# A change to a kernel

A Trainium2 kernel in raw Bass. Each change is traced through the code before it is run; then its result is given, and at the end why.

## The inputs

From the reference program:

~~~python
D_MODEL = 1024
BATCH = 1
SEQ = 256
DEPTH = 2
DEC_BATCH = 8
DEC_SEQ = 8
PAST_LEN = 2048
PAGE_SIZE = 128
A_HEADS = 8
A_HEAD_DIM = 64
A_WIDTH = A_HEADS * A_HEAD_DIM
DECAY_LORA = 64
AAA_LORA = 64
GATE_LORA = 128
A_PROJ = 3 * A_WIDTH + DECAY_LORA + AAA_LORA + GATE_LORA
B_BLOCKS = 8
B_WIDTH = 512
B_BLOCK = B_WIDTH // B_BLOCKS
CONV_W = 4
LRU_C = 8.0
C_HEADS = 4
C_KDIM = 128
C_VDIM = 128
C_KWIDTH = C_HEADS * C_KDIM
C_WIDTH = C_HEADS * C_VDIM
CHUNK = 64
N_IN = A_PROJ + 2 * B_WIDTH + 2 * C_KWIDTH + 2 * C_WIDTH + 3 * D_MODEL
D_FF = 2816
RMS_EPS = 1e-6
GN_EPS = 64e-5
kernel_name = 'hybrid_rwkv7_rglru_hgrn2_decode_step'
~~~

The reference program's inputs, by name, type and shape:

~~~text
x_prompt: float32 [1, 256, 1024]
x_sample: float32 [8, 8, 1024]
state_rwkv: float32 [2, 8, 8, 64, 64]
state_shift: float32 [2, 8, 1792]
state_lru: float32 [2, 8, 512]
state_conv: float32 [2, 8, 3, 512]
state_hgrn: float32 [2, 8, 4, 128, 128]
ffn1_pre_g: float32 [2, 1024]
ffn1_post_g: float32 [2, 1024]
ffn1_wg: float32 [2, 1024, 2816]
ffn1_wu: float32 [2, 1024, 2816]
ffn1_wd: float32 [2, 2816, 1024]
mix_pre_g: float32 [2, 1024]
mix_post_g: float32 [2, 1024]
w_in: float32 [2, 1024, 7936]
rwkv_mu: float32 [2, 1792]
rwkv_w0: float32 [2, 512]
rwkv_w2: float32 [2, 64, 512]
rwkv_a0: float32 [2, 512]
rwkv_a2: float32 [2, 64, 512]
rwkv_g2: float32 [2, 128, 512]
rwkv_k_k: float32 [2, 512]
rwkv_k_a: float32 [2, 512]
rwkv_r_k: float32 [2, 8, 64]
rwkv_ln_g: float32 [2, 512]
rwkv_ln_b: float32 [2, 512]
lru_conv_w: float32 [2, 4, 512]
lru_conv_b: float32 [2, 512]
lru_wa: float32 [2, 8, 64, 64]
lru_ba: float32 [2, 512]
lru_wx: float32 [2, 8, 64, 64]
lru_bx: float32 [2, 512]
lru_lam: float32 [2, 512]
hgrn_lb_logits: float32 [2, 512]
hgrn_norm_g: float32 [2, 512]
proj_a: float32 [2, 512, 1024]
proj_b: float32 [2, 512, 1024]
proj_c: float32 [2, 512, 1024]
w_out: float32 [2, 1024, 1024]
ffn2_pre_g: float32 [2, 1024]
ffn2_post_g: float32 [2, 1024]
ffn2_wg: float32 [2, 1024, 2816]
ffn2_wu: float32 [2, 1024, 2816]
ffn2_wd: float32 [2, 2816, 1024]
~~~

## The kernel

This version passes the check below. Parts that the changes do not touch are left out, as marked.

~~~python
from contextlib import ExitStack
import numpy as np
import concourse.bass as bass
from concourse import mybir
F32 = mybir.dt.float32
F32R = mybir.dt.float32r
U32 = mybir.dt.uint32
ALU = mybir.AluOpType
ACT = mybir.ActivationFunctionType
AX = mybir.AxisListType
P = 128
D = 1024
KD = D // P
L = 2
TP = 256
NB = 8
# ... lines 17 to 23 left out
BLK = 2048
# ... lines 25 to 27 left out
B_F1, B_A, B_B, B_C, B_G0, B_G1, B_PROJ, B_OUT, B_F2, NBLK = 0, 34, 42, 46, 54, 58, 66, 72, 76, 110
# ... lines 29 to 37 left out
NTURN = 2 * (B_G0 - B_B)
NLOAD = (NBLK - (B_G0 - B_B)) // 2
# ... lines 40 to 94 left out
def trunk(nc, xT, wstream, smallw, params, logits, consts, st_shift, st_rwkv, st_lru, st_conv, st_hgrn,
          yT, o_shift, o_rwkv, o_lru, o_conv, o_hgrn):
    ctx = ExitStack()
    with ctx:
# ... lines 99 to 107 left out
        split_store = nc.dram_tensor("split_store", (L * NTURN, P, 1024), F32).ap()
# ... lines 109 to 119 left out
        u, ulo = shared("u", KD, T, views=[("ulo", (KD * T,))])
# ... lines 121 to 146 left out
        ss2, wss = shared("ss2", 2, NB, CH, views=[("wss", (1024,))])
        ss, ssn = ss2[:, 0], ss2[:, 1]
        hs2, wha = shared("hs2", 2, NB, P, views=[("wha", (BLK,))])
        hs, hsn = hs2[:, 0], hs2[:, 1]
        shift_in = sb("shift_in", 14, NB)
        shift_out = sb("shift_out", 14, NB + 1)
        lru_in = sb("lru_in", 4, NB)
        lru_out = sb("lru_out", 4, NB + 1)
        conv_in = sb("conv_in", 4, NB, 3)
        conv_out = sb("conv_out", 4, NB + 1, 3)
        spc = sb("spc", 6, 4)
        ov, hfh, hfl, *whi, ovr = shared("ov", 64, T, views=[("hfh", (KF, T)), ("hfl", (KF, T)), ("whi0", (BLK,)), ("whi1", (BLK,))],
                                         whole=[("ovr", (64, T))])
        gs, h32 = ov[:, 60:62, :], ov[:, 62:64, :]
        gate, pbc, oa, lo = ov[:, 0:24, :], ov[:, 24:48, :], ov[:, 48:52, :], ov[:, 52:64, :]
        ob, oc = pbc[:, 0:4, :], pbc[:, 8:12, :]
        pa = gate[:, 0:14, :]
        logd, cum, cumm, kk0, kp, bb, gam, igam, gamm = (gate[:, 14 + i, :] for i in range(9))
        gate_in = gate[:, 23, :]
        xs, dd = pair[:, 0:3, :], pair[:, 3:6, :]
        kksq, rkr, nrm = (dd[:, i, :] for i in range(3))
        sqf = sq[:, :, :].rearrange("p a t -> p (a t)")
        hof = ho[:, :, :].rearrange("p a t -> p (a t)")
        def chunks(v):
            return v.rearrange("p (c s) -> p c s", c=NCH)
        abq = sqf.rearrange("p (c k s) -> p c k s", c=NCH, k=4)
        ao = [chunks(hof[:, 640 * i:640 * (i + 1)]) for i in range(2)]
        tinv, tinvt = chunks(hof[:, 1280:1920]), chunks(hof[:, 1920:2560])
        y_, ysq = (zs[:, :, :].rearrange("p c s -> p (c s)")[:, i * T:(i + 1) * T] for i in range(2))
        dev, sd = (ktok[:, :, :].rearrange("p c s -> p (c s)")[:, i * T:(i + 1) * T] for i in range(2))
        rsd = btok[:, :, :].rearrange("p c s -> p (c s)")[:, 0:T]
        def streams(v):
            return v.rearrange("p (b v) -> p b v", b=NB)
        ub = streams(zs[:, :, :].rearrange("p c s -> p (c s)")[:, 0:512])
        vb, tmpb = streams(hof[:, 0:512]), streams(hof[:, 640:1152])
        hq, hf, hk = xs[:, 0, :], xs[:, 1, :], xs[:, 2, :]
        pre, suf, gzs = dd[:, 0, :], dd[:, 1, :], dd[:, 2, :]
        qp, ks, att, sgq, sgf, sgz, osb, osq = (ho[:, i, :] for i in range(8))
        qps = qp, zs[:, :, :].rearrange("p c s -> p (c s)")[:, T:2 * T]
        kss = ks, ktok[:, :, :].rearrange("p c s -> p (c s)")[:, T:2 * T]
        vt3 = sqf[:, 0:384].rearrange("p (c v) -> p c v", c=3)
        kt3 = sqf[:, 384:768].rearrange("p (c v) -> p c v", c=3)
        hvb = streams(sqf[:, 768:1792])
        hst = sqf[:, 1792:2048].rearrange("p (b v) -> p b v", b=2)
        hv = ktok[:, :, :].rearrange("p c s -> p (c s)")[:, 0:T]
        hrt = zs[:, :, :].rearrange("p c s -> p (c s)")[:, 0:T]
        hrs = btok[:, :, :].rearrange("p c s -> p (c s)")[:, 0:T]
        XPW = 3 + TP + NB * (3 + TS)
        xp = pair[:, :, :].rearrange("p a t -> p (a t)")[:, 0:4 * XPW].rearrange("p (k n) -> p k n", k=4)
        xc, lr, li, la = gate[:, 8:12, :], sq[:, 4:8, :], ho[:, 0:4, :], ho[:, 4:8, :]
        lth, lb_, lge = lo[:, 0:4, :], lo[:, 4:8, :], lo[:, 8:12, :]
        merged = pbc[:, 12:20, :]
        wpc, wlt = (ovr[:, a:b, :].rearrange("p a t -> p (a t)") for a, b in ((24, 48), (60, 64)))
        branch_hi = [ovr[:, 52:56, :], ovr[:, 56:60, :], uh[:, 0:4, :]]
        branch_lo = [ovr[:, 48:52, :], ovr[:, 24:28, :], ovr[:, 32:36, :]]
        merged_hi, merged_lo = ovr[:, 24:32, :], ovr[:, 36:44, :]
        rooms = {"WA0": wha[:, 0:1024], "WA1": wha[:, 1024:2048], "WB0": whb[:, 0:1024], "WB1": whb[:, 1024:2048],
                 "U0": ulo[:, 0:1024], "U1": ulo[:, 1024:2048], "LO": wlt[:, 0:1024], "SS": wss[:, :],
                 "H0": whi[0][:, 0:1024], "H1": whi[0][:, 1024:2048]}
        for i in range(6):
            rooms[f"P{i}"] = wpc[:, 1024 * i:1024 * i + 1024]
        uflat = u[:, :, :].rearrange("p a t -> p (a t)")
        pre_raw, pre_low, pre_high = ([v[:, 1024 * h:1024 * h + 1024] for h in range(2)] for v in (uflat, ulo, wha))
        nl = [wha[:, T * k:T * k + T] for k in range(6)] + [ovr[:, 0, :], ovr[:, 4, :]]
        def full_half(h):
            j, c = half_block(h)
            if h < H_A:
                return raw[j % 2][:, 0:KD * P].rearrange("p (k n) -> p k n", k=KD)
            if H_PROJ <= h < H_OUT:
                return raw[j % 2][:, :].rearrange("p (k n) -> p k n", k=4)[:, :, 256 * c:256 * c + 256]
            return raw[j % 2][:, :].rearrange("p (k n) -> p k n", k=KD)[:, :, P * c:P * c + P]
        def split_half(h):
            return [rooms[r].rearrange("p (k n) -> p k n", k=4 if H_PROJ <= h < H_OUT else KD) for r in HOMES[h]]
        dps = ctx.enter_context(nc.psum_tensor("dps", [P, 4, 512], F32))
        mx = ctx.enter_context(nc.psum_tensor("mx", [P, 4, 512], F32))
        mx01 = mx[:, 0:2, :].rearrange("p b n -> p (b n)")
        mx23 = mx[:, 2:4, :].rearrange("p b n -> p (b n)")
        names = """ones_loaded const_loaded lg_loaded prm_loaded prm_ready sw_loaded shift_loaded lru_loaded ss_loaded hs_loaded
        block_done full_done half_done half_hi half_lo branch_hi branch_lo merged_hi merged_lo x_new x_first uh_first u_first sq_ready sq_added sq_last first_done hi_ready lo_ready uh_ready sum_done rt_ready u_ready u_half u_full nh_ready nl_ready x_spilled x_back turn_done turn_hi presplit silu_ready h_ready
        lgexp_in lgexp_out zero_ready pa_ready lora_in_ready lora_act_ready lora_done lora_ready
        kk0_ready kksq_ready kn_done norm_ready rkr_ready rk_done rkv_ready cumm_ready gam_ready ve_ready
        e_ready abq_done abq_ready tok_done tok_ready ao_ready z_done z_ready tinv_done tinvt_done tinv_ready tinvt_ready
        p_done pn_ready u_done uc_ready s_done s_ready y_done ye_ready sp_done spn_ready sy_done su_done
        suc_ready sst_done ye4_ready yt_done yt_ready mean_done dev_ready devsq_ready var_done sd_ready oa_ready
        ss_stored ssn_ready shift_stored shift_out_ready
        xc_ready gelu_ready lg_done lgate_ready spln_ready lam_ready a_ready b2_ready bs_ready ob_ready
        lru_out_ready lru_stored
        hsig_ready hq_ready att_done qk_ready ht_done ht_ready hkt_ready hst1_done hst1_ready
        hb_ready hst_done o_done osq_ready om_done osd_ready oc_ready hs_stored hsn_ready
        merged_ready y_stored lru_free ss_free hs_free""".split()
        S = {n: sem(n) for n in names}
        x_loaded = [sem(f"x_loaded{j}") for j in range(4)]
        w_loaded = [sem("w_loaded0"), sem("w_loaded1")]
        pre_loaded, pre_hi, pre_lo, pre_stored, turn_loaded, low_loaded = (
            [sem(f"{n}{h}") for h in range(2)]
            for n in ("pre_loaded", "pre_hi", "pre_lo", "pre_stored", "turn_loaded", "low_loaded"))
        pair_free = [sem("pair_free0"), sem("pair_free1")]
        def pcol(name, i, n=1):
            a = PCOL[name]
            return prm[:, a + i:a + i + n] if isinstance(i, int) else prm[:, bass.ds(i + a, n)]
        def gain(l, name, i):
            a = PCOL[name] + i
            return prm_all[:, l, a:a + 1]
        def next_norm(l, f):
            if f == 0:
                return l, 1, "mix_pre_g"
            return (l + 1, 0, "ffn1_pre_g") if l < L - 1 else None
        def tiles_at(t, i, n):
            return t[:, i:i + n, :] if isinstance(i, int) else t[:, bass.ds(i, n), :]
        def tile_at(t, i):
            return t[:, i, :] if isinstance(i, int) else t[:, bass.ds(i, 1), :].rearrange("p a t -> p (a t)")
        def wait_block(eng, l, f, j):
            eng.wait_ge(S["block_done"], l * NFF + (j + (B_A * f + 3)))
        def wait_half(eng, l, h):
            eng.wait_ge(S["half_done"], l * NHALF + (h + 1))
        def wait_full(eng, l, j):
            eng.wait_ge(S["full_done"], l * (B_PROJ - B_G0) + (j - B_G0 + 1))
        def wait_turn(eng, l, g):
            eng.wait_ge(S["turn_done"], l * NTURN + (g + 1))
        def landed(l, pair):
            return (l * NLOAD + pair - ((B_G0 - B_B) // 2 if 2 * pair >= B_G0 else 0)) * 16 + 16
        block = ctx.enter_context(nc.Block())
        def product_at(li, c, n=1):
            if li == 1:
                return mx01[:, c * P:(c + n) * P]
            return mx[:, 1, c * P:(c + n) * P] if c < NCH - 1 else mx[:, 3, 0:P]
        @block.sync
        def _(sp):
            sp.dma_start(cst[:, 0:2 * P], consts[:, 0:2 * P]).then_inc(S["ones_loaded"], 16)
            for j in range(4):
                sp.dma_start(x[:, 2 * j:2 * j + 2, :], xT[:, 2 * j:2 * j + 2, :]).then_inc(x_loaded[j], 16)
            def load(l, i, b, s):
                sp.dma_start(raw[s][:, :], wstream[bass.ds(l * NBLK + i * 2 + (b + s), 1), :, :]
                             .rearrange("a p n -> (a p) n")).then_inc(w_loaded[s], 16)
            def raw_free(l, j):
                if j < B_A + 2:
                    sp.wait_ge(S["lo_ready"], l * NFF + (j + 1))
                elif j < B_B + 2 or j >= B_PROJ + 2:
                    sp.wait_ge(S["half_lo"], l * NHALF + (last_half(j - 2) + 1))
                else:
                    wait_full(sp, l, j - 2)
            for l in range(L):
                if l == 0:
                    for s in range(2):
                        load(0, 0, 0, s)
                    sp.dma_start(cst[:, 2 * P:NCONST], consts[:, 2 * P:NCONST]).then_inc(S["const_loaded"], 16)
                with sp.Fori(1 - l, B_A // 2) as i:
                    for s in range(2):
                        sp.wait_ge(S["lo_ready"], l * NFF + i * 2 + (s + 1))
                        load(l, i, 0, s)
                order = mixer_order()
                for j in range(B_A, B_B):
                    s = j % 2
                    raw_free(l, j)
                    load(l, 0, order[j - B_A] - s, s)
                    if j == B_A + 3:
                        sp.wait_ge(S["x_new"], l * 12 + 8)
                        sp.dma_start(yT, x[:, :, :]).then_inc(S["x_spilled"], 16)
                for g in range(NTURN):
                    if g < 2:
                        raw_free(l, B_B + g)
                    else:
                        wait_turn(sp, l, g - 2)
                    sp.dma_start(raw[g % 2][:, 0:1024],
                                 wstream[l * NBLK + order[B_B - B_A + g // 2], :, 1024 * (g % 2):1024 * (g % 2) + 1024])\
                        .then_inc(turn_loaded[g % 2], 16)
                    sp.wait_ge(S["presplit"], l * NTURN + g + 1)
                    sp.dma_start(parts[g % 2][:, 1024:2048].bitcast(F32), split_store[l * NTURN + g, :, :])\
                        .then_inc(low_loaded[g % 2], 16)
                for j in range(B_G0, B_F2 + 2):
                    if j < B_G0 + 2:
                        wait_turn(sp, l, NTURN - 2 + j - B_G0)
                    else:
                        raw_free(l, j)
                    load(l, 0, j - j % 2, j % 2)
                    if j == B_G0 + 1:
                        sp.wait_ge(S["x_spilled"], l * 16 + 16)
                        sp.dma_start(x[:, :, :], yT).then_inc(S["x_back"], 16)
                with sp.Fori(0, B_A // 2 - 1) as i:
                    for s in range(2):
                        sp.wait_ge(S["lo_ready"], l * NFF + i * 2 + (B_A + 2 + s + 1))
                        load(l, i, B_F2 + 2, s)
            for j in range(4):
                sp.wait_ge(S["x_new"], 3 * L * 4 + j + 1)
                sp.dma_start(yT[:, 2 * j:2 * j + 2, :], x[:, 2 * j:2 * j + 2, :]).then_inc(S["y_stored"], 16)
            sp.wait_ge(S["y_stored"], 64)
        @block.gpsimd
        def _(pool):
            pool.dma_start(prm_all[:, :, :], params.rearrange("l p n -> p l n")).then_inc(S["prm_loaded"], 16)
            pool.dma_start(lg[:, :, :], logits).then_inc(S["lg_loaded"], 16)
            nc.gpsimd.memset(E[:, :, :, :], 0.0).then_inc(S["zero_ready"], 1)
            nc.gpsimd.memset(YE[:, :, :], 0.0).then_inc(S["zero_ready"], 1)
            for free in ("lru_free", "ss_free", "hs_free"):
                pool.sem_inc(S[free], 1)
            def lay(t, l):
                return t[bass.ds(l, 1)]
            for l in range(L):
                pool.wait_ge(S["sum_done"], l * 6 + 1)
                pool.dma_start(sw[:, :, :], lay(smallw, l).rearrange("a p k n -> (a p) k n"))\
                    .then_inc(S["sw_loaded"], 16)
                pool.dma_start(shift_in[:, :, :], lay(st_shift, l).rearrange("a p k n -> (a p) k n"))\
                    .then_inc(S["shift_loaded"], 16)
                pool.dma_start(lru_in[:, :, :], lay(st_lru, l).rearrange("a p k n -> (a p) k n"))\
                    .then_inc(S["lru_loaded"], 16)
                pool.dma_start(conv_in[:, :, :, :].rearrange("p k b n -> p k (b n)"),
                               lay(st_conv, l).rearrange("a p k n -> (a p) k n")).then_inc(S["lru_loaded"], 16)
                order = mixer_order()[B_B - B_A:]
                for q in range(len(order) + 1):
                    for h in range(2):
# ... lines 356 to 369 stand in the diff
                                      pa[:, :, TP:T].rearrange("p k (b n) -> p k b n", b=NB)[:, :, :, TS - 1])\
                    .then_inc(S["shift_out_ready"], 1)
                pool.wait_ge(S["shift_out_ready"], l + 1)
                pool.dma_start(lay(o_shift, l).rearrange("a p k n -> (a p) k n"), shift_out[:, :, :])\
                    .then_inc(S["shift_stored"], 16)
                pool.wait_ge(S["shift_stored"], l * 16 + 16)
                for p in range(HP):
                    n = l * HP + p
                    pool.wait_ge(S["oa_ready"], n + 1)
                    pool.dma_start(ss[:, :, :], st_rwkv[bass.ds(n, 1)].rearrange("a p b v -> (a p) b v"))\
                        .then_inc(S["ss_loaded"], 16)
                    pool.wait_ge(S["ssn_ready"], n + 1)
                    pool.dma_start(o_rwkv[bass.ds(n, 1), :, 0:1, :].rearrange("a p b v -> (a p) (b v)"), st[:, 4, :])\
                        .then_inc(S["ss_stored"], 16)
                    pool.dma_start(o_rwkv[bass.ds(n, 1), :, 1:NB + 1, :].rearrange("a p b v -> (a p) b v"),
                                   ssn[:, :, :]).then_inc(S["ss_stored"], 16)
                    pool.wait_ge(S["ss_stored"], n * 32 + 32)
                    pool.sem_inc(S["ss_free"], 1)
                pool.wait_ge(S["lru_out_ready"], l + 1)
                pool.dma_start(lay(o_lru, l).rearrange("a p k n -> (a p) k n"), lru_out[:, :, :])\
                    .then_inc(S["lru_stored"], 16)
                pool.dma_start(lay(o_conv, l).rearrange("a p k n -> (a p) k n"),
                               conv_out[:, :, :, :].rearrange("p k b n -> p k (b n)")).then_inc(S["lru_stored"], 16)
                pool.wait_ge(S["lru_stored"], l * 32 + 32)
                pool.sem_inc(S["lru_free"], 1)
                for p in range(4):
                    n = l * 4 + p
                    pool.wait_ge(S["oc_ready"], n + 1)
                    pool.dma_start(hs[:, :, :], st_hgrn[bass.ds(n, 1)].rearrange("a p b v -> (a p) b v"))\
                        .then_inc(S["hs_loaded"], 16)
                    pool.wait_ge(S["hsn_ready"], n + 1)
                    pool.dma_start(o_hgrn[bass.ds(n, 1), :, 0:1, :].rearrange("a p b v -> (a p) (b v)"), hst[:, 1, :])\
                        .then_inc(S["hs_stored"], 16)
                    pool.dma_start(o_hgrn[bass.ds(n, 1), :, 1:NB + 1, :].rearrange("a p b v -> (a p) b v"),
                                   hsn[:, :, :]).then_inc(S["hs_stored"], 16)
                    pool.wait_ge(S["hs_stored"], n * 32 + 32)
                    pool.sem_inc(S["hs_free"], 1)
            pool.wait_ge(S["shift_stored"], 16 * L)
            pool.wait_ge(S["lru_stored"], 32 * L)
            pool.wait_ge(S["ss_stored"], 32 * HP * L)
            pool.wait_ge(S["hs_stored"], 32 * 4 * L)
        @block.tensor
        def _(pe):
            pe.sem_inc(S["block_done"], 2)
            pe.wait_ge(S["ones_loaded"], 16)
            def block_in(l, half, s):
                pe.wait_ge(w_loaded[s], landed(l, half))
            def pair_wait(l, qhalf, s):
                pe.wait_ge(pair_free[s], l * (NPAIR // 2) + qhalf + 1)
            def product(out, h, k, n0, src, first, last):
                wh, wl = split_half(h)
                hi, lo_ = src
                for i, (w, v) in enumerate(((wh, hi), (wh, lo_), (wl, hi))):
                    m = pe.matmul(out, w[:, k, n0:n0 + P], v[:, k, :], start=first and i == 0,
                                  stop=last and i == 2, skip_group_check=True)
                return m
            def low_rank_tiles(l):
                for h in range(H_A):
                    pe.wait_ge(S["half_lo"], l * NHALF + (h + 1))
# ... lines 429 to 468 left out
            def turn_pieces(l, p):
                done = [0]
                def some(n):
                    for i in range(done[0], done[0] + n):
# ... lines 473 to 476 left out
                        if i % 8 == 0:
                            pe.wait_ge(S["turn_hi"], l * NTURN + g + 1)
                            pe.wait_ge(low_loaded[g % 2], (l * (NTURN // 2) + g // 2) * 16 + 16)
# ... lines 480 to 515 left out
            def split_tiles(s, kt, hi, lo_, half, first=True, last=True, k0=0, norm=None, ends=None):
                wh, wl = (v[s][:, 0:kt * 256].rearrange("p (k n) -> p k n", k=kt) for v in (whi, wlo))
                order = [(c, k, 0) for c in range(2) for k in range(kt)]
                if norm:
                    order = [(c, k, 0) for k in range(2) for c in range(2)]
                    order += [(c, k, j) for j in range(1, 4) for c in range(2) for k in (2 * j, 2 * j + 1)]
                for c, k, j in order:
# ... lines 523 to 832 left out
                        if h == NHALF - 1 and k == 0:
                            added_sum(l, 3)
                        elif h == NHALF - 1 and k == KD - 1:
                            next_sum(l, 3)
                        m = product(dps[:, 2 * (j % 2) + c, 0:T], h, k, 0, (merged_hi, merged_lo), k == 0, k == KD - 1)
                    m.then_inc(S["half_done"], 1)
                post_sum(l, 3)
                ffn(l, B_F2, Q_F2, 1)
        @block.scalar
        def _(act):
            def fn(out, in_, f, **kw):
                return nc.scalar.activation(out, in_, f, **kw)
            act.wait_ge(S["zero_ready"], 4)
            def root(l, idx):
                act.wait_ge(S["sum_done"], l * 6 + (idx + 1))
                fn(rt[:, :], mx[:, 3, 0:T], ACT.Sqrt, scale=1.0 / D, bias=epst[:, 0:1]).then_inc(S["rt_ready"], 1)
            def high_input(l, name, j, ready=None):
                m = fn(uh[:, 2 * j, :], x[:, 2 * j, :], ACT.Copy, scale=gain(l, name, 2 * j))
                if j == 0:
                    m.then_inc(S["uh_first"], 1)
                if ready:
                    act.wait_ge(S["x_new"], ready)
                fn(uh[:, 2 * j + 1, :], x[:, 2 * j + 1, :], ACT.Copy, scale=gain(l, name, 2 * j + 1))\
                    .then_inc(S["uh_ready"], 1)
            def square(j):
                fn(u[:, 2 * j:2 * j + 2, :], x[:, 2 * j:2 * j + 2, :], ACT.Square).then_inc(S["sq_ready"], 1)
            def enter(l, n, name):
                act.wait_ge(S["x_first"], l * 3 + n)
                high_input(l, name, 0, l * 12 + (4 * n + 1))
                square(0)
                for j in range(1, 4):
                    act.wait_ge(S["x_new"], l * 12 + (4 * n + j + 1))
                    high_input(l, name, j)
                    square(j)
            def read_squared(l, s, k, name):
                src = dps[:, 2 * s:2 * s + 2, 0:T]
                fn(sq[:, k:k + 2, :], src, ACT.Square).then_inc(S["sq_ready"], 1)
                fn(ho[:, k, :], src[:, 0, :], ACT.Copy, scale=gain(l, name, k))
                fn(ho[:, k + 1, :], src[:, 1, :], ACT.Copy, scale=gain(l, name, k + 1)).then_inc(pair_free[s], 1)
            def read_last(l, c, name):
                src, k = dps[:, 2 + c, 0:T], KD - 2 + c
                fn(sq[:, k, :], src, ACT.Square).then_inc(S["sq_last" if c else "sq_ready"], 1)
                m = fn(ho[:, k, :], src, ACT.Copy, scale=gain(l, name, k))
                if c:
                    m.then_inc(pair_free[1], 1)
            def sqrt_table():
                fn(epst[:, 2:3], epst[:, 0:1], ACT.Sqrt)
            def split_hi(l, i, j, s, f):
                act.wait_ge(w_loaded[s], i * 16 + landed(l, ((B_F1, B_F2)[f] + j) // 2))
                wait_block(act, l, f, i * 2 + (j - 2))
                fn(whi[s][:, :], raw[s][:, :], ACT.Copy).then_inc(S["hi_ready"], 1)
            def read_pair(l, j, s, dst, f, n=2):
                if j < B_B:
                    wait_half(act, l, last_half(j))
                elif j < B_G0:
                    wait_turn(act, l, 2 * (j - B_B) + 1)
                else:
                    wait_full(act, l, j)
                return fn(dst, dps[:, 2 * s:2 * s + n, 0:T], f)
            def presplit_hi(l, i):
                for h in range(2):
                    act.wait_ge(pre_loaded[h], l * (NTURN * 8) + 16 + i * 16)
                    fn(pre_high[h], pre_raw[h], ACT.Copy).then_inc(pre_hi[h], 1)
            def ffn(l, b, f):
                q = (Q_F1, Q_F2)[f]
                post = ("ffn1_post_g", "ffn2_post_g")[f]
                with act.Fori(0, KF // 2) as i:
                    split_hi(l, i, 2, 0, f)
                    act.wait_ge(pair_free[0], l * (NPAIR // 2) + i + (q // 2 + 2))
                    fn(gs[:, :, :], gs[:, :, :], ACT.Silu).then_inc(S["silu_ready"], 1)
                    if f == 0:
                        presplit_hi(l, i)
                    split_hi(l, i, 3, 1, f)
                sqrt_table()
                for j in range(11):
                    if j % 3 == 2:
                        wait_block(act, l, f, KF + j)
                        read_squared(l, j // 3 % 2, j // 3 * 2, post)
                    if j < 10:
                        split_hi(l, 0, KF + j + 2, j % 2, f)
                    if f == 0 and j == 1:
                        presplit_hi(l, KF // 2)
                if f == 0:
                    high(l, 0)
                    high(l, 1)
                elif l < L - 1:
                    split_hi(l + 1, 0, 0, 0, 0)
                act.wait_ge(S["first_done"], l * 2 + f + 1)
                read_last(l, 0, post)
                wait_block(act, l, f, KF + 11)
                read_last(l, 1, post)
                root(l, 4 * f + 1)
                if f == 0:
                    high(l, 2)
                elif l < L - 1:
                    split_hi(l + 1, 0, 1, 1, 0)
                if next_norm(l, f):
                    enter(*next_norm(l, f))
                    if f == 0:
                        high(l, 3)
                    root(next_norm(l, f)[0], 2 * next_norm(l, f)[1])
            def high(l, h):
                j, c = half_block(h)
                if c == 0:
                    act.wait_ge(w_loaded[j % 2], landed(l, j // 2))
                if h == 0:
                    act.wait_ge(S["presplit"], l * NTURN + NTURN)
                elif h == 1:
                    wait_block(act, l, 0, B_A - 2)
                elif h == 2:
                    wait_block(act, l, 0, B_A - 1)
                elif h == H_PROJ:
                    act.wait_ge(S["lg_done"], l * 2 + 2)
                elif h == H_PROJ + 2:
                    act.wait_ge(S["hs_free"], l * 4 + 5)
                if 4 <= h < H_PROJ or h >= H_PROJ + 4:
                    wait_half(act, l, max(h - 4, 1))
                fn(split_half(h)[0], full_half(h), ACT.Copy).then_inc(S["half_hi"], 1)
            def key_square(n):
                act.wait_ge(S["kk0_ready"], n + 1)
                fn(kksq, kk0, ACT.Square).then_inc(S["kksq_ready"], 1)
            def key_norm(n):
                act.wait_ge(S["kn_done"], n + 1)
                fn(nrm, mx[:, 3, 0:T], ACT.Sqrt).then_inc(S["norm_ready"], 1)
            def decays(n):
                act.wait_ge(S["cumm_ready"], n + 1)
                fn(gam, cum, ACT.Exp)
                fn(igam, cum, ACT.Exp, scale=-1.0)
                fn(gamm, cumm, ACT.Exp).then_inc(S["gam_ready"], 1)
                for h in range(2):
                    r = slice(CH * h, CH * h + CH)
                    m = fn(E[r, 4, :, r], chunks(xs[r, 2, :]), ACT.Copy)
                m.then_inc(S["ve_ready"], 1)
            def read_turn(l, p, i):
                j, t = B_B + 3 * p + i, 8 + 4 * p + 2 * i if i < 2 else 2 * p
                read_pair(l, j, j % 2, pbc[:, t:t + 2, :], ACT.Copy).then_inc(pair_free[j % 2], 1)
            def turn_high(l, g):
                act.wait_ge(turn_loaded[g % 2], (l * (NTURN // 2) + g // 2) * 16 + 16)
                fn(parts[g % 2][:, 0:1024], raw[g % 2][:, 0:1024], ACT.Copy).then_inc(S["turn_hi"], 1)
            def rwkv_pair(l, p, more):
                n = l * HP + p
                act.wait_ge(S["tok_done"], n * 3 + 1)
                fn(btok[:, :, :], chunks(mx23[:, 0:640]), ACT.Copy).then_inc(S["tok_ready"], 1)
                act.wait_ge(S["tok_done"], n * 3 + 2)
                fn(ktok[:, :, :], chunks(mx01[:, 0:640]), ACT.Copy).then_inc(S["tok_ready"], 1)
                act.wait_ge(S["tok_done"], n * 3 + 3)
                fn(vtok[:, :, :], chunks(mx[:, 2, 0:T]), ACT.Copy).then_inc(S["tok_ready"], 1)
                if p:
                    turn_high(l, 6 * p + 1)
                for li in range(1, 6):
                    nch = NCH if li <= 2 else NCH - 1
                    act.wait_ge(S["z_done"], n * 6 + (li + 1))
                    fn(zs[:, 0:nch, :], mx01[:, 0:nch * P].rearrange("p (c s) -> p c s", c=nch), ACT.Copy)\
                        .then_inc(S["z_ready"], 1)
                    if li == 4:
                        read_turn(l, p, 0)
                    if li == 3:
                        if more:
                            key_square(n + 1)
                        turn_high(l, 6 * p + 2)
                    if li == 4 and more:
                        key_norm(n + 1)
                if more:
                    decays(n + 1)
                turn_high(l, 6 * p + 3)
                turn_high(l, 6 * p + 4)
                read_turn(l, p, 1)
                turn_high(l, 6 * p + 5)
                act.wait_ge(S["yt_done"], n + 1)
                fn(y_, mx[:, 3, 0:T], ACT.Copy).then_inc(S["yt_ready"], 1)
# ... lines 1003 to 1155 left out
        def _(dve):
            def tt(out, a, b, op):
                return nc.vector.tensor_tensor(out, a, b, op)
# ... lines 1159 to 1178 left out
            tt(lgt[:, 2, :], lg[:, 0, :], lg[:, 1, :], ALU.max)
            fence()
            for i in range(L):
                m = tt(lgt[:, i, :], lg[:, i, :], lgt[:, 2, :], ALU.subtract)
            m.then_inc(S["lgexp_in"], 1)
            def lower_bounds():
                dve.wait_ge(S["lgexp_out"], 1)
                tt(lgt[:, 0, :], lgt[:, 2, :], lgt[:, 3, :], ALU.add)
# ... lines 1187 to 1194 left out
            def low_half(l, h):
                hi, lo_ = split_half(h)
                dve.wait_ge(S["half_hi"], l * NHALF + (h + 1))
                if h == 4:
                    dve.wait_ge(S["ss_free"], l * HP + 1)
                elif h == H_PROJ + 1:
                    dve.wait_ge(S["ss_free"], (l + 1) * HP + 1)
                elif h == H_PROJ + 2:
                    wait_full(dve, l, B_PROJ - 1)
                tt(lo_, full_half(h), hi.bitcast(F32), ALU.subtract).then_inc(S["half_lo"], 1)
            def scale(l, idx):
                dve.wait_ge(S["rt_ready"], l * 6 + (idx + 1))
                nc.vector.reciprocal(rs[:, :], rt[:, :])
                fence()
            def times_scale(out, in_):
                return mul(out, in_, rs[:, :].unsqueeze(1).to_broadcast([P, 2, T]))
            def low_input(l, n, name, j, rest=None):
                def low(k):
                    return stt(ul[:, k, :], x[:, k, :], gain(l, name, k), uh[:, k, :].bitcast(F32), ALU.mult, ALU.subtract)
                if j == 0:
                    dve.wait_ge(S["uh_first"], l * 3 + (n + 1))
                    low(0).then_inc(S["u_first"], 1)
                    if rest:
                        rest()
                    dve.wait_ge(S["uh_ready"], l * 12 + (4 * n + 1))
                else:
                    dve.wait_ge(S["uh_ready"], l * 12 + (4 * n + j + 1))
                    low(2 * j)
                low(2 * j + 1).then_inc(S["u_ready"], 1)
            def add_squares(l, idx, j):
                dve.wait_ge(S["sq_ready"], l * 24 + (4 * idx + j + 1))
                m = tt(sq[:, 2 * j, :], sq[:, 2 * j, :], sq[:, 2 * j + 1, :], ALU.add)
                if j:
                    fence()
                    m = tt(sq[:, 0, :], sq[:, 0, :], sq[:, 2 * j, :], ALU.add)
                if j == 2:
                    m.then_inc(S["sq_added"], 1)
            def border(l, idx, step, following):
                def scaled(j):
                    k = slice(2 * j, 2 * j + 2)
                    times_scale(ho[:, k, :], ho[:, k, :])
                    fence()
                def renew(k):
                    return stt(x[:, k, :], ho[:, k, :], step, x[:, k, :], ALU.mult, ALU.add)
                scale(l, idx)
                for k in range(2):
                    mul(ho[:, k, :], ho[:, k, :], rs[:, :])
                    fence()
                    renew(k).then_inc(S["x_new" if k else "x_first"], 1)
                for j in range(4):
                    if j == 0 and following:
                        low_input(*following, j, lambda: scaled(1))
                    else:
                        if j < 3:
                            scaled(j + 1)
                        if following:
                            low_input(*following, j)
                    if j < 3:
                        renew(slice(2 * j + 2, 2 * j + 4)).then_inc(S["x_new"], 1)
            def split_lo(l, f, i, j, s):
                dve.wait_ge(S["hi_ready"], l * NFF + i * 2 + (B_A * f + j + 1))
                tt(wlo[s][:, :], raw[s][:, :], whi[s][:, :].bitcast(F32), ALU.subtract).then_inc(S["lo_ready"], 1)
# ... lines 1257 to 1262 stand in the diff
                split_lo(l, f, 0, 1, 1)
                scale(l, 4 * f)
                with dve.Fori(0, KF // 2) as i:
                    wait_block(dve, l, f, i * 2)
                    times_scale(gs[:, :, :], dps[:, 0:2, 0:T]).then_inc(pair_free[0], 1)
                    split_lo(l, f, i, 2, 0)
                    if f == 0:
                        presplit_lo(l, i)
                    dve.wait_ge(S["silu_ready"], l * 22 + i + (11 * f + 1))
                    wait_block(dve, l, f, i * 2 + 1)
                    mul(h32, dps[:, 2:4, 0:T], gs[:, :, :]).then_inc(pair_free[1], 1)
                    fence()
                    times_scale(h32, h32)
                    fence()
                    nc.vector.tensor_copy(tiles_at(hfh, i * 2, 2), h32)
                    fence()
                    tt(tiles_at(hfl, i * 2, 2), h32, tiles_at(hfh, i * 2, 2).bitcast(F32), ALU.subtract)
                    dve.drain().then_inc(S["h_ready"], 1)
                    split_lo(l, f, i, 3, 1)
                if l == f == 0:
                    lower_bounds()
                for j in range(2, 12):
                    split_lo(l, f, 0, KF + j, j % 2)
                    if f == 0 and j == 3:
                        presplit_lo(l, KF // 2)
                    if j in (4, 7, 10):
                        add_squares(l, 4 * f + 1, j // 3 - 1)
                if f == 0:
                    low_half(l, 0)
                    low_half(l, 1)
                elif l < L - 1:
                    split_lo(l + 1, 0, 0, 0, 0)
                border(l, 4 * f + 1, 0.5, next_norm(l, f))
            def token_shift(l, src, k0, nk, strided, parts=(0, 1)):
                mu0 = PCOL["rwkv_mu"]
                if strided is None:
                    s, sh, mu = src[:, k0:k0 + nk, :], shift_in[:, k0:k0 + nk, :], prm[:, mu0 + k0:mu0 + k0 + nk]
                else:
                    s = src[:, 0:12, :].rearrange("p (i j) t -> p i j t", i=3)[:, :, bass.ds(strided, 1), :]\
                        .rearrange("p i j t -> p i (j t)")
                    sh = shift_in[:, 0:12, :].rearrange("p (i j) t -> p i j t", i=3)[:, :, bass.ds(strided, 1), :]\
                        .rearrange("p i j t -> p i (j t)")
                    mu = prm[:, mu0:mu0 + 12].rearrange("p (i j) -> p i j", i=3)[:, :, bass.ds(strided, 1)]\
                        .rearrange("p i j -> p (i j)")
                d = dd[:, 0:nk, :]
                ds_, sd_ = (v[:, :, TP:T].rearrange("p i (b t) -> p i b t", b=NB) for v in (d, s))
                if 0 in parts:
                    tt(d[:, :, 1:TP], s[:, :, 0:TP - 1], s[:, :, 1:TP], ALU.subtract)
                    ts(d[:, :, 0:1], s[:, :, 0:1], -1.0, ALU.mult)
                    for i in range(nk):
                        tt(ds_[:, i, :, 1:TS], sd_[:, i, :, 0:TS - 1], sd_[:, i, :, 1:TS], ALU.subtract)
                        tt(ds_[:, i, :, 0], sh[:, i, :], sd_[:, i, :, 0], ALU.subtract)
                    fence()
                if 1 not in parts:
                    return None
                mul(d, d, mu.unsqueeze(2).to_broadcast([P, nk, T]))
                fence()
                return tt(xs[:, 0:nk, :], d, s, ALU.add)
            def half(kind, h, a, b):
                r = slice(CH * h, CH * h + CH)
                return mul(E[r, kind, :, r], chunks(a[r, :]), chunks(b[r, :]))
            r_, k_, v_ = (xs[:, i, :] for i in range(3))
            def prepare(l, p, step):
# ... lines 1326 to 1333 left out
                elif step == 2:
                    ts(logd, tile_at(lo, p), -EM05, ALU.mult)
                    ts(bb, a_, 1.0, ALU.subtract, pcol("rwkv_k_a", p), ALU.mult)
# ... lines 1337 to 1340 left out
                elif step == 3:
                    tt(cumm, cum, logd, ALU.subtract).then_inc(S["cumm_ready"], 1)
# ... lines 1343 to 1364 left out
            def rwkv_pair(l, p, more):
# ... lines 1366 to 1378 left out
                tt(tinvt, identb, ao[0], ALU.subtract)
                level_part(1).then_inc(S["ao_ready"], 1)
                dve.wait_ge(S["z_done"], n * 6 + 1)
                tt(tinv, identb, chunks(mx01[:, 0:640]), ALU.subtract).then_inc(S["tinv_ready"], 1)
                if more:
                    prepare(l, p + 1, 0)
                for li in range(1, 6):
# ... lines 1386 to 1404 left out
                    if nt:
                        dve.wait_ge(S["tinv_done"], n * 4 + li)
                        tt(tinv[:, 0:nt, :], tinv[:, 0:nt, :], chunks_of(mx23[:, 0:nt * P]), ALU.subtract)\
# ... lines 1408 to 1410 left out
                    m = tt(tinvt[:, 0:first, :], tinvt[:, 0:first, :], chunks_of(product_at(li, 0, first)), ALU.subtract)
                    if first < nch:
                        m = tt(tinvt[:, first, :], tinvt[:, first, :], product_at(li, first), ALU.subtract)
                    m.then_inc(S["tinvt_ready"], 1)
                dve.wait_ge(S["ss_free"], n + 1)
# ... lines 1416 to 1448 left out
                stt(pn[:, :], mx[:, 1, 0:CH], -1.0, ps1[:, :], ALU.mult, ALU.subtract).then_inc(S["spn_ready"], 1)
# ... lines 1450 to 1460 left out
                for h in range(2):
                    r = slice(CH * h, CH * h + CH)
                    m = tt(YE[r, NCH - 1, r], mx[r, 3, 0:CH], ps1[r, :], ALU.add)
                m.then_inc(S["ye4_ready"], 1)
                dve.wait_ge(S["sst_done"], n + 1)
                tt(ssn[:, :, :], ss[:, :, :], streams(mx[:, 0, :]), ALU.add)
# ... lines 1467 to 1486 left out
                tt(dev, dev, tile_at(oa, p), ALU.add)
# ... lines 1488 to 1516 left out
            def rglru(l):
                dve.wait_ge(S["lru_free"], l + 1)
# ... lines 1519 to 1535 left out
                tt(lbs, lbs, h0, ALU.add)
# ... lines 1537 to 1550 left out
            def low_branch(l, br):
                src = (oa, ob, oc)[br]
                dve.wait_ge(S["branch_hi"], l * 3 + (br + 1))
                tt(branch_lo[br], src[:, :, :], branch_hi[br].bitcast(F32), ALU.subtract).then_inc(S["branch_lo"], 1)
            def hgrn_head(l, p):
# ... lines 1556 to 1599 left out
                dve.wait_ge(S["hs_free"], n + 1)
# ... lines 1601 to 1612 left out
                tt(hsn[:, :, :], hsn[:, :, :], streams(mx01), ALU.add).then_inc(S["hsn_ready"], 1)
# ... lines 1614 to 1622 left out
            for l in range(L):
# ... lines 1624 to 1654 left out
                tt(spc[:, 3, :], spc[:, 3, :], spc[:, 2, :], ALU.add)
# ... lines 1656 to 1664 left out
                def low_normed(a, b):
                    dve.wait_ge(S["nh_ready"], l * 2 + 1 + a // 4)
                    for k in range(a, b):
                        m = tt(nl[k], u[:, k, :], nh[:, k, :].bitcast(F32), ALU.subtract)
# ... lines 1669 to 1703 left out
                def low_merged(i):
                    k = slice(2 * i, 2 * i + 2)
                    dve.wait_ge(S["merged_hi"], l * 4 + (i + 1))
                    tt(merged_lo[:, k, :], merged[:, k, :], merged_hi[:, k, :].bitcast(F32), ALU.subtract)\
# ... lines 1708 to 1710 left out
                for h in range(H_PROJ, H_OUT):
# ... lines 1712 to 1717 left out
                    if br:
                        fence()
                        m = tt(merged[:, k, :], merged[:, k, :], xs[:, 0:2, :], ALU.add)
# ... lines 1721 to 1764 left out
def kernel(**inputs):
    import concourse.bacc as _bacc
    from concourse.bass_utils import run_bass_kernel_spmd as _run
    I = {k: np.asarray(v) for k, v in inputs.items()}
# ... lines 1769 to 1784 left out
    arrays = {"wstream": np.stack(blocks)}
# ... lines 1786 to 1824 left out
~~~

## The check

Each version is built for the chip and then run in the instruction-level simulator with its race detector on. The run must end, and the outputs must be finite and agree with the reference within bounds. A version can fail by a data race, a semaphore race, a deadlock, NaN or inf, wrong values, a read of memory that it has not written, or a refusal by the build. The simulator fills memory that was never written with NaN and refuses most reads of bytes that still belong to an earlier tile.

## Change 1, to the kernel above

~~~diff
--- before.py
+++ after.py
@@ -356,14 +356,15 @@
                         g = l * NTURN + 2 * (q - 1) + h
                         if q:
                             pool.wait_ge(pre_lo[h], l * len(order) + q)
+                        if q < len(order):
+                            pool.dma_start(pre_raw[h], wstream[l * NBLK + order[q], :, 1024 * h:1024 * h + 1024])\
+                                .then_inc(pre_loaded[h], 16)
+                        if q:
                             pool.dma_start(split_store[g, :, :], pre_low[h].bitcast(F32)).then_inc(pre_stored[h], 16)
                     for h in range(2):
                         if q:
                             pool.wait_ge(pre_stored[h], (l * len(order) + q) * 16)
                             pool.sem_inc(S["presplit"], 1)
-                        if q < len(order):
-                            pool.dma_start(pre_raw[h], wstream[l * NBLK + order[q], :, 1024 * h:1024 * h + 1024])\
-                                .then_inc(pre_loaded[h], 16)
                 pool.wait_ge(S["pa_ready"], l + 1)
                 nc.gpsimd.tensor_copy(shift_out[:, :, 0:1], pa[:, :, TP - 1:TP])
                 nc.gpsimd.tensor_copy(shift_out[:, :, 1:NB + 1],
@@ -1257,6 +1258,7 @@
             def presplit_lo(l, i):
                 for h in range(2):
                     dve.wait_ge(pre_hi[h], l * (NTURN // 2) + 1 + i)
+                    dve.wait_ge(S["presplit"], l * NTURN + i * 2)
                     tt(pre_low[h], pre_raw[h], pre_high[h].bitcast(F32), ALU.subtract).then_inc(pre_lo[h], 1)
             def ffn(l, b, f):
                 q = (Q_F1, Q_F2)[f]
~~~

### Trace

1. The diff, in order.
 - Hunk 1, gpsimd: inside the first `for h` loop, the `dma_start` into `pre_raw[h]` (guard `q < len(order)`, increments `pre_loaded[h]` by 16) moves ahead of the `split_store` DMA from `pre_low[h]`. The later copy, after the `pre_stored[h]` wait, goes away.
 - Hunk 2, vector: `presplit_lo` gains `dve.wait_ge(S["presplit"], l * NTURN + i * 2)` before the `tt` that writes `pre_low[h]`.

2. Counts. `NTURN = 2 * (54 - 42) = 24`, and `len(order)` is 12, so q runs 0..12. `presplit_lo` runs with i = 0..10 in the Fori (KF // 2 = 11 from D_FF / 256) and with i = 11 afterwards. T is 256 + 64 = 320.

3. Does the new DVE wait deadlock? At l=0, i=0 it asks for 0. At i=1 it asks for 2. Pool makes those two increments at q=1 after both `pre_stored` reach 16, which needs only `pre_lo[h] >= 1` from trip i=0. At i=11 it asks for 22, made at q=11 from `pre_lo` = 11. For l=1, i=0 it asks for 24, the full count of layer 0. Each target depends only on earlier trips, so no cycle forms.

4. Semaphore counts of the moved load. ACT waits for `pre_loaded[h]` at `l * 192 + 16 + i * 16`; twelve loads of 16 per layer give 192, so the values still match. Load q on half h is issued after `pre_lo[h] >= l * 12 + q`. That value follows `pre_hi[h]`, which follows ACT's wait on the preceding load. No two loads of one half are therefore in flight on one semaphore. `pre_stored[h]` is still waited in full each q before the next store. Those counts close.

5. Does the early load overwrite `pre_raw[h]` before its readers finish? ACT reads it for `pre_high`, and DVE reads it in `tt(pre_low[h], pre_raw[h], ...)`, whose completion increments `pre_lo[h]`. Pool waits for exactly that, so those reads are over.

6. Who else owns those bytes? `pre_raw, pre_low, pre_high` are slices of `(uflat, ulo, wha)` at `1024 * h:1024 * h + 1024`. `uflat` is `u` flattened. `u, ulo = shared("u", KD, T, views=[("ulo", (KD * T,))])` gives `u` 8 * 320 = 2560 elements and `ulo` 2560 elements too. The body of `shared` is left out, so its layout is judged from its uses.

7. Other uses of `shared`: `ss2` has 2 * 8 * 64 = 1024 elements with `wss` 1024; `hs2` has 2 * 8 * 128 = 2048 with `wha` 2048. `ov` has 64 * 320 = 20480, and its views total 7040 + 7040 + 2048 + 2048 = 18176, ending before `gs` at 60 * 320 = 19200. Views therefore lie inside the base tensor from its start. A single view of 2560 in a base of 2560 can only cover all of it. Hence `pre_low[h]` is byte for byte `pre_raw[h]`, and the subtraction runs in place.

8. Pool at q=1, h=0, l=0: `wait_ge(pre_lo[0], 1)`; the low half now sits in elements 0..1023 of `u`. The DMA `wstream[order[1], :, 0:1024]` into `pre_raw[0]` is issued, writing those elements. Next the DMA `split_store[0] <- pre_low[0]` is issued, reading the same elements. No wait on `pre_loaded[0]` or `pre_stored[0]` stands between them.

9. Does the shared queue order them? The Trainium skill's DMA page states that two DMAs through the same engine or queue are not ordered, and that waiting on the first one's completion semaphore orders them. The load may write before, during or after the store's read. The previous order had `wait_ge(pre_stored[h], ...)` before the load, which protected this aliased region; that protection is gone.

10. Does the new DVE wait help? It delays the next in-place subtraction until the stores finish, but not the load already in flight. It guards `pre_low` as if it were a separate buffer. ACT likewise begins from `pre_loaded[h]` only and rewrites `pre_high`, which lies in `wha`, a different region; DVE's earlier read of it is over.

11. Extent: q=0 has no store and q=12 has no load. The conflict exists at q = 1..11 for both halves in both layers. Stored low parts could also become raw next-block weights, but the unordered overlap is present on every schedule and precedes any output comparison. The forecast is a data race in SBUF between the pool's load and its store.

Verdict before the run: it fails with a data race (chance of passing: 3 in 100).

### Result

The version failed with a data race.

~~~text
RaceCondition: Single-core race (core 0)
READ(ulo) without proper synchronization with prior op WRITE(u) that updates pre_loaded0 to 32, but this READ only waited on pre_loaded0 >= 16. Both are SDMA packets (numbered per (queue, engine) ring, over the whole run, in the order their producers registered them): prior is packets on SWDGE queue 0 (qPoolDynamic) engines 0,1,2,3,4,5,6,7,8,9,10,11,12,13,14,15 (#8 on engine 0); current is packets on SWDGE queue 0 (qPoolDynamic) engines 0,1,2,3,4,5,6,7,8,9,10,11,12,13,14,15 (#9 on engine 0): same ring (engine 0), but no packet from #8 up to (not including) #9 carries DMB, and a bit on the late [cut]
Prior Instruction I-526 :  PL DMACopy wait:S[pre_lo0]>=1 out=[dt.float32@u_set:[[2560, 128], [1, 1024]]] in=[dt.float32@in_wstream_set+12320768:[[2048, 128], [1, 1024]]] queue=qPoolDynamic mode=Copy oob_is_err=True cce_op=AluOpType.bypass single_packet=False ant_dge_precooked=False  update:S[pre_loaded0]+=16
Current Instruction I-527 :  PL DMACopy out=[dt.float32@split_store_set:[[1024, 128], [1, 1024]]] in=[dt.float32@ulo_set:[[2560, 128], [1, 1024]]] queue=qPoolDynamic mode=Copy oob_is_err=True cce_op=AluOpType.bypass single_packet=False ant_dge_precooked=False  update:S[pre_stored0]+=16
~~~

## Trying a fix

Step 8 found it: I-526 loads `u` (`pre_loaded0` to 32), I-527 reads `ulo` having waited only for 16; the message is cut. The early load needs bytes the store does not read: `pre_low` can overwrite `pre_high`, if ACT waits for both halves' stores.

~~~diff
--- before.py
+++ after.py
@@ -207,5 +207,5 @@
             rooms[f"P{i}"] = wpc[:, 1024 * i:1024 * i + 1024]
         uflat = u[:, :, :].rearrange("p a t -> p (a t)")
-        pre_raw, pre_low, pre_high = ([v[:, 1024 * h:1024 * h + 1024] for h in range(2)] for v in (uflat, ulo, wha))
+        pre_raw, pre_low, pre_high = ([v[:, 1024 * h:1024 * h + 1024] for h in range(2)] for v in (uflat, wha, wha))
         nl = [wha[:, T * k:T * k + T] for k in range(6)] + [ovr[:, 0, :], ovr[:, 4, :]]
         def full_half(h):
@@ -894,4 +894,5 @@
                 for h in range(2):
                     act.wait_ge(pre_loaded[h], l * (NTURN * 8) + 16 + i * 16)
+                    act.wait_ge(S["presplit"], l * NTURN + i * 2)
                     fn(pre_high[h], pre_raw[h], ACT.Copy).then_inc(pre_hi[h], 1)
             def ffn(l, b, f):
~~~

The load now writes `u` while the store reads `wha`. ACT's new target, 2i per layer, needs only low parts of earlier trips, so no cycle forms. DVE subtracts in place over `pre_high`, element by element. The risk is the longer life of `wha`: its last store ends before `high(l, 0)` passes `presplit` at 24, and later users likely follow that wait. No space is added, so a pass is likely. Chance of passing: 88 in 100.

The patched version passed the check.

The pass confirms that the early load no longer meets the store, with the counts closing; it was not run on a chip. This is a cure: load and store still overlap, in separate bytes. Given up is the overlap of ACT's next copy with the stores; half 0 even waits for half 1's. The DVE wait on `presplit` is now implied through `pre_hi`. In the forecast, "`presplit` at 24" fits layer 0; layer 1 needs 48. That the later users of `wha` come after that wait rests in part on lines left out, `HOMES` among them, and there only the pass supports it.

## Why change 1 failed

The rule is the Trainium skill's DMA page's: one queue does not order a read after an earlier DMA's write; the page has the issuing engine wait on that write's completion semaphore. Before the change the load came last, behind `pool.wait_ge(pre_stored[h], ...)`, so the store met only the low part that `pre_lo[h]` vouches for.

The values on a chip could be harmed. A store on the same queue may see or miss the earlier load's write, and nothing orders the 16 engines, so `split_store` could receive raw weights of the next block. Not run on a chip.

The trace in hindsight. The forecast was right. Steps 8 and 9 decided it: the load goes out before the store with no completion wait between them, and the message names that pair at q=1. Step 7 inferred the aliasing from view sizes because the body of `shared` is left out; the message bears it out by setting a write of `u` against a read of `ulo`. Step 3's counts stand on recount: 0 at the first trip, 22 at i=11, 24 at the start of layer 1. The patched version makes ACT wait for the same counts. The trace named no second fault, and none showed in the patched version's run.

To carry over. When a load is moved ahead of a store, on the same DMA queue or another, check whether their SBUF views share bytes, and whether the store's completion wait, which used to stand before the load, is now behind it.
